# A change to a kernel

A Trainium2 kernel in raw Bass. Each change is traced through the code before it is run; then its result is given, and at the end why.

## The inputs

From the reference program:

~~~python
D_MODEL = 2048
BATCH = 1
SEQ = 256
DEPTH = 1
CTX_LEN = 256
GRID_W = 64
ATTN_HEADS = 8
ATTN_HEAD_DIM = 64
ATTN_VALUE_DIM = 2 * ATTN_HEAD_DIM
ATTN_WIDTH = ATTN_HEADS * ATTN_VALUE_DIM
QK_WIDTH = 2 * ATTN_HEADS * ATTN_HEAD_DIM
ROPE_THETA = 10000.0
Q_BLOCK = 128
POOL_WINDOWS = (2, 4, 8, 16)
POOL_GROUPS = len(POOL_WINDOWS)
POOL_WIDTH = D_MODEL // 2
POOL_GROUP_DIM = POOL_WIDTH // POOL_GROUPS
N_BRANCHES = 2
D_FF = 4 * D_MODEL
EPS = 1e-6
Q_OFF = 0
K_OFF = Q_OFF + QK_WIDTH
V_OFF = K_OFF + QK_WIDTH
P_OFF = V_OFF + ATTN_WIDTH
G_OFF = P_OFF + POOL_WIDTH
IN_WIDTH = G_OFF + N_BRANCHES * D_MODEL
DEPTH_2 = 2
N_MIXERS = 3
HEAD_DIM = 64
ROPE_DIM = HEAD_DIM // 4
ROPE_THETA_2 = 500000.0
NORM_EPS = 1e-5
A_HEADS = D_MODEL // HEAD_DIM
A_KV_HEADS = A_HEADS // 8
A_GROUP = A_HEADS // A_KV_HEADS
A_WIDTH = A_HEADS * HEAD_DIM
A_KV_WIDTH = A_KV_HEADS * HEAD_DIM
A_IN = 2 * A_WIDTH + 2 * A_KV_WIDTH
A_WINDOW = 128
A_QBLOCK = 128
B_HEADS = D_MODEL // HEAD_DIM
def setup_inputs(seed=0):
    out = dict(first_inputs(seed))
    for name, value in second_inputs(seed + 1).items():
        if name != "x":
            out[name + "_2"] = value
    return out
def setup_inputs(seed=0):
    import zlib
    import numpy as np
    out = dict(_drawn_inputs(seed))
    spreads = {}
    factors = {'q_norm_w': 4.414,
     'k_norm_w': 3.638,
     'lambda_q1': 8.0,
     'lambda_q2': 3.935,
     'norm_w_2': 8.0,
     'final_norm_w_2': 2.784,
     'a_sinks_2': 8.0,
     'b_cmp_k_pos_2': 8.0,
     'b_cmp_k_w1_2': 3.632,
     'b_cmp_k_w2_2': 3.637,
     'b_cmp_v_pos_2': 6.603}
    for name, (base, spread) in spreads.items():
        noise = np.random.default_rng([zlib.crc32(name.encode()), seed]).standard_normal(out[name].shape)
        drawn = base * np.exp(spread * noise) if base else spread * noise
        out[name] = __import__('jax').numpy.asarray(drawn.astype(out[name].dtype))
    for name, factor in factors.items():
        out[name] = (out[name] * factor).astype(out[name].dtype)
    return out
~~~

## The kernel

This version passes the check below. Parts that the changes do not touch are left out, as marked.

~~~python
from contextlib import ExitStack
import concourse.bass as bass
import concourse.mybir as mybir
import numpy as np
F32, F32R, I32 = mybir.dt.float32, mybir.dt.float32r, mybir.dt.int32
ACT = mybir.ActivationFunctionType
ALU = mybir.AluOpType
AX = mybir.AxisListType
P = 128
D = 2048
KT = D // P
NW = 512
UK = 4
L = 256
# ... lines 15 to 19 left out
HD = 64
# ... lines 21 to 30 left out
UNITS = _g = 0
for _name, _nu, _ng in PHASES:
    UNIT[_name], GROUP[_name] = UNITS, _g
    UNITS, _g = UNITS + _nu, _g + _ng
FRONT = [("u", 0), ("u", 1), ("k", 0), ("k", 1), ("q", 0), ("q", 1), ("v", 0), ("v", 1)]
FRONT_COLS = {"q": 0, "k": W1, "v": 2 * W1, "u": 3 * W1}
EARLY_CONDITIONS = {2: 2, 3: 2}
FRONT_CONDITIONS = ((0, 4, 0, 1, 1, 1, 1, 2), (1, 1, 1, 1, 1, 1, 1, 1), (1, 1, 1, 1, 1, 1, 0, 0))
COLUMNS_AT, LAST_COLUMNS_AT = 2, (7, 6, 6)
FRONT_SUMS = ((0, 0, 2, 0, 0, 0, 2, 2), (0, 0, 2, 2, 0, 0, 2, 2), (0, 0, 2, 2, 0, 0, 2, 2), (1, 1, 2, 2, 1, 1, 2, 0))
BY_BLOCK = [(b, rows) for b, (name, _) in enumerate(FRONT) for rows in range(2 if name in "kv" else 1)]
FRONT_PRODUCTS = [[(0, 0), (1, 0), (2, 0), (3, 0), (2, 1), (3, 1)] + BY_BLOCK[6:]] + 3 * [BY_BLOCK]
CONDITIONS1 = 8
# ... lines 44 to 50 stand in the diff
for _u in range(32):
    LOADED_BEHIND[_u + 2] += (CONDITIONS_AT[_u] if _u < 24 else 0) * ["mod"]
    LOADED_BEHIND[_u + 2] += (FRONT_SUMS[(_u + 1) // 8][(_u + 1) % 8] if _u < 31 else 0) * ["sum"]
for _name, _at in (("up", CONDITIONS_UP), ("wo", CONDITIONS_WO)):
    for _i in _at:
        LOADED_BEHIND[UNIT[_name] + _i] += ["sum"]
for _e in range(4):
    for _i in CONDITIONS_MLP[min(_e, 1)]:
        LOADED_BEHIND[UNIT["mlp"] + 16 * _e + _i] += ["sum"]
LOADS = CONDITIONS_FIRST * ["mod"]
for _u in range(UNITS):
    LOADS += ["plain"] + LOADED_BEHIND[_u]
LOAD_OF_UNIT = [n for n, kind in enumerate(LOADS) if kind == "plain"]
# ... lines 64 to 92 left out
def dit_kernel(nc, a, out):
    ctx = ExitStack()
    sb = lambda n, s, d=F32: ctx.enter_context(nc.sbuf_tensor(n, s, d))
    sem = lambda n: ctx.enter_context(nc.semaphore(n))
# ... lines 97 to 115 left out
    res, rows, big = arena[:, 0:4096], arena[:, 4096:8192], arena[:, 8192:16384]
    res3, rows3 = v3(res, D), v3(rows, D)
# ... lines 118 to 122 left out
    modcol = sb("modcol", [P, 64])
    scale_x, shift_x = sb("scale_x", [P, KT]), sb("shift_x", [P, KT])
    sel = sb("sel", [P, P + 2])
# ... lines 126 to 129 left out
    lam = sb("lam", [P, 8])
    m8, s8 = sb("m8", [P, 2, 8]), sb("s8", [P, 2, 8])
    ropc, rops = sb("ropc", [P, T, ROT]), sb("rops", [P, T, ROT])
    gate_b = sb("gate_b", [P, T, B_GATES])
    pos2 = sb("pos2", [P, T], I32)
    modrow1 = big[:, 0:512]
    mtmp = v3(big[:, 1024:2048], NW)
    vec1, vec2 = big[:, 2048:2176], big[:, 2176:2304]
    lamv = v3(big[:, 2304:2560], HD)
    qkw = v3(big[:, 2560:2688], HD)
    qkws = v3(big[:, 2688:2816], HD)
    rcos, rsin = v3(big[:, 2816:3200], HD), v3(big[:, 3200:3584], HD)
    posf, ang, angk, invf = (v3(big[:, 3584 + 16 * n:3600 + 16 * n], ROT) for n in range(4))
# ... lines 143 to 149 stand in the diff
    u_rows = v3(big[:, 6144:8192], W1)
    front_out = {("q", 0): qk6[:, 0:2], ("k", 0): qk6[:, 2:4], ("k", 1): qk6[:, 4:6], ("v", 0): v1[:, 0:2], ("v", 1): v1[:, 2:4],
                 ("u", 0): u_rows}
    gates = v3(big, 2 * D)
    dT = v3(res[:, 2048:4096], L)
    cflat = sb("cflat", [P, 2 * KT + 30])
    cvec = cflat[:, 0:2 * KT].rearrange("p (k c) -> p k c", c=2)
    band = rows[:, 2048:4096].rearrange("p (s g n) -> p s g n", s=2, g=4)
    poolw = big[:, 6144:8192].rearrange("p (g c n) -> p g c n", g=4, c=2)
    cosw, sinw = v3(tab[:, 0:384], HD), v3(tab[:, 384:768], HD)
    heads = v3(res[:, 0:2048], L)
    prob = v3(rows[:, 0:1024], NW)
    probT = rows[:, 1792:2304]
# ... lines 163 to 166 left out
    strips = osq
    upa, upb = v3(res[:, 0:1024], NW), v3(res[:, 1024:2048], NW)
# ... lines 169 to 200 left out
    ATTN["a"].update(
        qT=queries_of(qT_a), kT=(kT_a, kT_a), gate=qkv[:, 6144:7168], half=4 * [qkv[:, 7168:8192]], norm=qkv[:, 9216:9472],
# ... lines 203 to 207 left out
    ATTN["b"].update(
        qT=queries_of(qT_b), kT=(kTs, kTw), gate=qkv[:, 9216:10240], half=half_b, norm=tab[:, 384:640],
# ... lines 210 to 227 left out
    aux = ctx.enter_context(nc.psum_tensor("aux", [P, 2, NW], F32))
    aux_flat = aux[:, :, :].rearrange("p b n -> p (b n)")
# ... lines 230 to 238 left out
    silu_exp, modw_ready, strips_ready = sem("silu_exp"), sem("modw_ready"), sem("strips_ready")
    sumsq_ready, mean_ready, rstd_ready = sem("sumsq_ready"), sem("mean_ready"), sem("rstd_ready")
    normed = sem("normed")
    modcol_ready, modcol_taken = sem("modcol_ready"), sem("modcol_taken")
    modrow_ready, bias_in, c_in, rows_in = sem("modrow_ready"), sem("bias_in"), sem("c_in"), sem("rows_in")
    ctx_in, first_params_in, b_mod_in = sem("ctx_in"), sem("first_params_in"), sem("b_mod_in")
    cond_ready, lam_done, sin_arg, sin_done = sem("cond_ready"), sem("lam_done"), sem("sin_arg"), sem("sin_done")
    lam_sum, half_set = sem("lam_sum"), sem("half_set")
    pool_in, pooled, pooled_copied = sem("pool_in"), sem("pooled"), sem("pooled_copied")
    slab_ready, slab_turned, slabT_ready = sem("slab_ready"), sem("slab_turned"), sem("slabT_ready")
    scores1, max1, exp1, attn1 = sem("scores1"), sem("max1"), sem("exp1"), sem("attn1")
    attn_turned, attnT_ready, head_out, head_done = sem("attn_turned"), sem("attnT_ready"), sem("head_out"), sem("head_done")
# ... lines 251 to 256 stand in the diff
    x_in = [sem(f"x_in{n}") for n in range(4)]
    squared, res_done, norm_ready = (sem(n) for n in ("squared", "res_done", "norm_ready"))
    ctx_cond_ready, x_scaled = sem("ctx_cond_ready"), sem("x_scaled")
    zeroed, q_roped, sinks_set = sem("zeroed"), sem("q_roped"), sem("sinks_set")
    gT_ready, gates_turned = sem("gT_ready"), sem("gates_turned")
    weighted, final_act, final_dve = sem("weighted"), sem("final_act"), sem("final_dve")
    masks_in, roped, dup_ready, norm_set = (sem(n) for n in ("masks_in", "roped", "dup_ready", "norm_set"))
    flat_turned, flat_copied, norm_turned, norm_copied = (sem(n) for n in (
        "flat_turned", "flat_copied", "norm_turned", "norm_copied"))
    scored, topped, sink_set, exped, weighed, summed, round_summed, taken, gate_tanh, o_ready, o_hi = (sem(n) for n in (
        "scored", "topped", "sink_set", "exped", "weighed", "summed", "round_summed", "taken", "gate_tanh", "o_ready", "o_hi"))
    probs_turned = sem("probs_turned0"), sem("probs_turned1")
# ... lines 269 to 277 left out
        b, rows = FRONT_PRODUCTS[p // 12][p % 12]
# ... lines 279 to 281 left out
        (quarter, n) = divmod(p, 12)
        b, rows = FRONT_PRODUCTS[quarter][n]
# ... lines 284 to 304 left out
    def _(sp):
        count = {"load": 0, "plain": 0, "mod": 0, "sum": 0}
        def load(kind, src, width=NW):
# ... lines 308 to 310 left out
            if n >= 4:
# ... lines 312 to 314 left out
                elif before[-1] == "mod":
                    sp.wait_ge(cond_used, before.count("mod"))
                else:
                    sp.wait_ge(cond_summed, before.count("sum"))
# ... lines 319 to 355 left out
        for quarter in range(4):
# ... lines 357 to 391 left out
        for t, half, through, n in ((0, 0, final_act, 1), (0, 1, final_act, 2), (1, 0, final_dve, 1), (1, 1, final_act, 3)):
            cols = slice(half * W1, (half + 1) * W1)
# ... lines 394 to 397 left out
    def _(pool):
        pool.memset(neghalf[:, :], -0.5).then_inc(half_set, 1)
        first = [
            (sel[:, :], a["c_sel"]),
# ... lines 402 to 456 left out
        at = ATTN["a"]
# ... lines 458 to 484 left out
    def _(act):
# ... lines 486 to 488 left out
        def split_halves(first, n, i=None, per=0, loads=0):
            loads = loads or per
            for k, half in ((h // 2, h % 2) for h in range(first, first + n)):
                if k < UNITS:
                    n = LOAD_OF_UNIT[k]
                    if k == half == 0:
                        act.wait_ge(first_half_in, 16)
                    elif half == 0 or k == 0:
                        act.wait_ge(raw_in[n % 4], plus(16 * (n // 4 + 1), 4 * loads, i))
                    if k >= 2:
                        act.wait_ge(units_used, plus(2 * k - 3 + half, 2 * per, i))
                    on = slice(half * UK // 2, (half + 1) * UK // 2)
                    act.activation(whi[:, k % 2, on], raw[:, n % 4, on], ACT.Copy).then_inc(hi_ready, 1)
# ... lines 502 to 507 left out
        def build(g, k, dst, scale=None, shift=None, i=None, per=0):
# ... lines 509 to 511 left out
            if scale is None:
                act.activation(out2, v3(bank, L), ACT.Copy).then_inc(hi_rounded, 1)
            elif shift is None:
                for n in range(2):
                    ins = act.activation(dst[:, k + n, :], bank[:, n * L:(n + 1) * L], ACT.Copy, scale=scale(k + n))
                ins.then_inc(hi_rounded, 1)
            else:
# ... lines 519 to 524 left out
                act.activation(out2, v3(mtmp[:, g % 2, :], L), ACT.Copy).then_inc(hi_rounded, 1)
        act.dma_start(c_rows[0:16], a["c"].rearrange("(r n) -> r n", n=P)).then_inc(c_in, 16)
        act.dma_start(c_rows[16:32], a["c_ctx"].rearrange("(r n) -> r n", n=P)).then_inc(c_in, 16)
        act.dma_start(ident[:, :], a["c_ident"]).then_inc(c_in, 16)
        act.dma_start(vec1[0:96, :], a["b_mod"].rearrange("(r n) -> r n", n=P)).then_inc(b_mod_in, 16)
        act.wait_ge(half_set, 1)
        act.activation(m8[:, 0, :], neghalf[:, 0:8], ACT.Silu)
        act.wait_ge(setup_turned, 1)
        act.activation(cols1[:, 96:128], aux[:, 0, 0:32], ACT.Copy).then_inc(cols_ready, 1)
        act.wait_ge(cols_ready, 1)
        act.activation(silu_c[:, :, :].rearrange("p c k -> p (c k)"), cols1[:, 96:128], ACT.Silu).then_inc(silu_exp, 1)
        def first_squares(i):
            if i > 0:
                act.wait_ge(sumsq_ready, i)
            act.activation(junk, arena[:, i * D:(i + 1) * D], ACT.Square, accum_out=lam[:, 4 + i:5 + i]).then_inc(sumsq_ready, 1)
        def copy_front_condition(m):
# ... lines 541 to 546 stand in the diff
            dst = (xhi[:, 4 * quarter + 2 * pair:4 * quarter + 2 * pair + 2, :], chi[:, 2 * pair:2 * pair + 2, :])[rows]
            act.wait_ge(turned, n + 1)
            act.wait_ge((cond_ready, ctx_cond_ready)[rows], quarter + 1)
            if n >= 2:
                act.wait_ge(xt_ready, n - 1)
            if rows:
                act.wait_ge(units_used, 16 * quarter)
            for c in range(2):
                kt = 4 * quarter + 2 * pair + c
                ins = act.activation(mtmp[:, n % 2, c * L:(c + 1) * L], turn[:, n % 2, c * L:(c + 1) * L], ACT.Identity,
                                     scale=scale[:, kt:kt + 1], bias=shift[:, kt:kt + 1])
            link(ins)
            act.activation(dst, v3(mtmp[:, n % 2, :], L), ACT.Copy).then_inc(hi_rounded, 1)
# ... lines 560 to 567 left out
        def take_product(p):
            front_done(act, p)
            act.activation(front_destination(p), banks(p), ACT.Copy).then_inc(acc_freed, 1)
        copy_front_condition(0)
        act.wait_ge(setup_turned, 2)
        act.activation(cols1[:, 0:96], turn[:, 0, 0:96], ACT.Copy)
        act.activation(big[:, 2304:2688], turn[:, 1, 0:384], ACT.Copy)
        act.activation(sinks[:, :], turn[:, 1, 384:416], ACT.Copy)
        act.activation(cols2[:, :], turn[:, 0, P:P + V_END], ACT.Copy).then_inc(cols_ready, 1)
# ... lines 577 to 584 left out
        for quarter in range(4):
            for b in range(8):
# ... lines 587 to 600 left out
                if quarter < 3 and b == LAST_COLUMNS_AT[quarter]:
# ... lines 602 to 606 left out
                    take_product(products[-1])
                if (quarter, b) == (0, 1):
                    act.wait_ge(ctx_in, 16)
                    for i in range(T, 2 * T):
                        first_squares(i)
                if quarter and b == 1:
                    for n in range(2):
                        front_build(4 * quarter + 2 + n)
                if quarter in (1, 2) and b in (1, 5):
                    copy_front_condition(2 * (quarter + 1) + (b == 5))
                if quarter == 1 and b == 0:
                    act.wait_ge(lam_sum, 1)
                    act.activation(lam[:, 2:4], lam[:, 0:2], ACT.Exp).then_inc(lam_done, 1)
# ... lines 620 to 630 stand in the diff
            for d in range(2):
                ins = act.activation(dT[:, 2 * g + d, :], acc[:, 3, d * L:(d + 1) * L], ACT.Copy,
                                     scale=cols2[:, V_POOL + 2 * g + d:V_POOL + 2 * g + d + 1])
            ins.then_inc(y_ready, 1)
        def copy_head(h):
            act.wait_ge(head_turned, h + 1)
            act.activation(heads[:, h, :], aux[:, 1, 256:512], ACT.Copy, scale=cols2[:, V_SUBLN:V_SUBLN + 1]).then_inc(headT_ready, 1)
        def round_up(g):
            src = dT[:, 2 * g:2 * g + 2, :] if g < 4 else heads[:, 2 * g - 8:2 * g - 6, :]
            act.wait_ge(units_used, 2 * (UNIT["up"] - 4 + 2 * (g // 4) + 1) + 2)
            if g < 4:
                act.wait_ge(y_ready, g + 1)
            else:
                act.wait_ge(headT_ready, 2 * g - 6)
            act.activation(xhi[:, 2 * g:2 * g + 2, :], src, ACT.Copy).then_inc(up_hi, 1)
        for h in range(HEADS1):
            act.wait_ge(slab_turned, 1 + (h + 1))
            act.activation(slabT, aux_flat[:, 0:768], ACT.Copy).then_inc(slabT_ready, 1)
# ... lines 649 to 654 left out
            def copy_probs(t):
                act.wait_ge(attn_turned, plus(t + 1, T, h))
                act.activation(probT, aux[:, 0, :], ACT.Copy).then_inc(attnT_ready, 1)
            def copy_output(t):
                act.wait_ge(head_out, plus(t + 1, T, h))
                act.activation(orow[:, t, :], acc[:, 2, 0:VD], ACT.Copy).then_inc(head_sq, 1)
# ... lines 661 to 687 left out
        def round_total(b):
            act.wait_ge(cond_summed, SUM["gates"] + (4 * b + 4 if b < 4 else 32))
            if 0 < b < 4:
                act.wait_ge(modcol_ready, 1 + CONDITIONS1 + b)
            act.activation(total_halves(b)[0], total_of(b), ACT.Copy).then_inc(total_rounded, 1)
        u0 = UNIT["up"]
        for i in range(4):
            split(u0 + 4 * i + 2, 1)
            if i == 2:
                act.wait_ge(up_ready, 8)
                act.activation(ones[:, :], sel[:, 0:P], ACT.Copy).then_inc(ones_ready, 1)
# ... lines 699 to 712 left out
        def build_rows(g, t, k, dst):
# ... lines 714 to 721 left out
            act.activation(dst[:, k:k + 4, t * P:(t + 1) * P], v3(mtmp[:, g % 2, :], P), ACT.Copy).then_inc(hi_rounded, 1)
# ... lines 723 to 763 left out
        def quarter(e, u0, b0, loads=16):
            for g in range(4):
                split(u0 + 3 + 2 * g, 1, e, 16, loads)
                act.wait_ge(squared, plus(b0 - BUILD["hidden"] - 4 + 2 + g + 1, 4, e))
                act.activation(hhi[:, 2 * g:2 * g + 2, :], v3(hid4[:, g], L), ACT.Copy).then_inc(hi_rounded, 1)
# ... lines 769 to 796 left out
        def copy_turned(name):
            act.wait_ge(flat_turned, FLAT[name] + 1)
            act.activation(FLAT_TO[name], turn_flat, ACT.Copy).then_inc(flat_copied, 1)
        def copy_norm(n, at):
            act.wait_ge(norm_turned, n + 1)
            act.activation(at["norm"], aux[:, 1, 0:L], ACT.Copy).then_inc(norm_copied, 1)
        u0 = UNIT["a_in"]
        for g in range(5):
# ... lines 805 to 818 left out
            if g == 0:
                act.wait_ge(norm_ready, 1)
                scaled(kv_a, banks(0), ACT.Copy, norm).then_inc(acc_freed, 1)
            else:
                scaled(q2[:, :, (g - 1) * NW:g * NW], banks(g), ACT.Copy, norm_q).then_inc(acc_freed, 1)
        def attention(name):
# ... lines 825 to 842 left out
            def copy_probs(q):
# ... lines 844 to 847 left out
                act.activation(at["probT"][q % 2][:, 0:2 * keys], turn[:, 0, 0:2 * keys], ACT.Copy).then_inc(probsT_ready[0], 1)
                if name == "b":
                    act.wait_ge(probs_turned[1], s0 + q + 1)
                    act.activation(at["probT"][q % 2][:, 512:512 + 2 * keys], turn[:, 1, 0:2 * keys], ACT.Copy)\
                       .then_inc(probsT_ready[1], 1)
            def gate_tanhs(g):
                act.wait_ge(half_normed, 2 * (z0 + g) + 2)
                act.wait_ge(taken, r0 + 2 * g)
                act.activation(at["gate"], at["half"][g], ACT.Tanh).then_inc(gate_tanh, 1)
            def outputs(n):
                g, t = divmod(n, T)
                act.wait_ge(taken, r0 + n + 1)
                act.activation(ghi[:, 4 * g:4 * g + 4, t * P:(t + 1) * P], v3(at["o"][n], P), ACT.Copy).then_inc(o_hi, 1)
# ... lines 861 to 863 left out
            for q in range(ns + 3):
# ... lines 865 to 868 left out
                elif q == ns:
# ... lines 870 to 887 left out
        for n in range(4):
# ... lines 889 to 899 left out
            if n < 3:
                scaled(kv6[:, :, n * NW:(n + 1) * NW], banks(g0 + n), ACT.Copy, norm).then_inc(acc_freed, 1)
            else:
                act.activation(gT, banks(g0 + 3)[:, 0, 0:L], ACT.Copy).then_inc(gT_ready, 1)
        def step(kind, n):
            if kind == "turn":
                copy_turned(n)
            elif kind == "norm":
                copy_norm(n, ATTN["b"])
            elif kind == "hidden":
                act.wait_ge(hid_ready, n + 1)
                act.activation(hx, aux[HD:HD + 60, 0, 0:256], ACT.Copy).then_inc(gelu_x, 1)
                act.wait_ge(gelu_arg, n + 1)
                act.activation(hy, hy, ACT.Tanh, scale=0.7978845608028654).then_inc(gelu_tanh, 1)
            elif kind == "turn_hidden":
                act.wait_ge(hT_turned, n + 1)
                if n == 0:
                    act.activation(hT, v3(aux[:, 1, 0:120], 60), ACT.Copy).then_inc(hT_ready, 1)
                else:
                    for k in range(2):
                        src = aux[:, 1, k * 60:(k + 1) * 60].rearrange("p (g n) -> p g n", g=KVG)
                        ins = act.activation(hT_wide[:, k, :].rearrange("p (g h n) -> p g h n", g=KVG, h=HG),
                                             src.unsqueeze(2).to_broadcast([P, KVG, HG, NC]), ACT.Copy)
                    ins.then_inc(hT_ready, 1)
            elif kind == "out":
                act.wait_ge(cmp_out, n + 1)
                if n == 0:
                    for c in range(2):
                        on = slice(c * HD, (c + 1) * HD)
                        ins = act.activation(kc_pair[on, :, c, :], aux[on, 0, 0:60].rearrange("p (g n) -> p g n", g=KVG), ACT.Copy)
                    ins.then_inc(cmp_stored, 1)
                else:
                    act.activation(v_all, aux[0:HG * NC, 0, 0:256], ACT.Copy).then_inc(cmp_stored, 1)
        for u in range(16):
# ... lines 934 to 939 left out
            if u % 4 == 3:
                group_done(u0 + 13 + u)
                scaled(q2[:, :, u // 4 * NW:(u // 4 + 1) * NW], banks(g0 + u // 4), ACT.Copy, norm_q).then_inc(acc_freed, 1)
# ... lines 943 to 947 left out
        for t in range(T):
# ... lines 949 to 951 left out
            for half in range(t, 2):
                part = rows3[:, t, half * W1:(half + 1) * W1]
                act.activation(part, part, ACT.Copy, scale=rstd[:, t:t + 1]).then_inc(final_act, 1)
    @block.vector
    def _(dve):
        dve.sem_inc(modcol_taken, 1)
        link, looped = chained(dve, dve_chain)
        bc = lambda ap, shape: ap.to_broadcast(shape)
        def split_halves(first, n, i=None, per=0):
            for k, half in ((h // 2, h % 2) for h in range(first, first + n)):
                if k < UNITS:
                    on = slice(half * UK // 2, (half + 1) * UK // 2)
                    dve.wait_ge(hi_ready, plus(2 * k + 1 + half, 2 * per, i))
# ... lines 965 to 972 left out
        def build(g, k, hi, lo, scale=None, shift=False, i=None, per=0):
# ... lines 974 to 978 left out
            elif scale is None:
# ... lines 980 to 996 left out
        dve.tensor_copy(strips.rearrange("p (n k) -> p n k", k=4), ident[:, :].rearrange("p (k n) -> p n k", k=4))\
# ... lines 998 to 1006 left out
        mc = modcol[:, :].rearrange("p (s c) -> p c s", c=2)
# ... lines 1008 to 1025 left out
        def take_front_condition(m):
            quarter, shift = divmod(m, 2)
            at = (0 if shift else 32) + 8 * quarter
            dve.wait_ge(modcol_ready, 1 + m + 1)
            dve.tensor_reduce(modcol[:, at:at + 8].rearrange("p (s c) -> p s c", c=2),
                              aux[:, 1, 0:32].rearrange("p (s c k) -> p s c k", s=4, c=2), AX.X, ALU.add).then_inc(modcol_taken, 1)
            dve.wait_ge(modcol_taken, 1 + m + 1)
# ... lines 1033 to 1095 left out
        def sum_rows(total, c, k, tiles, i=None):
            n = LOAD_OF_SUM[c]
            if tiles[0] == 0:
                dve.wait_ge(raw_in[n % 4], plus(16 * (n // 4 + 1), 80, i))
            for kk in tiles:
                kt = UK * k + kk
                x = cflat[:, 2 * kt:2 * kt + 1]
                if kt == 0:
                    ins = dve.tensor_scalar(total, raw[:, n % 4, kk], x, None, ALU.mult)
                else:
                    ins = dve.scalar_tensor_tensor(total, raw[:, n % 4, kk], x, total, ALU.mult, ALU.add)
                if kk < UK - 1:
                    link(ins, i)
            if tiles[-1] == UK - 1:
# ... lines 1110 to 1119 stand in the diff
        first_mean(0)
        first_norm(0)
        take_front_condition(1)
        dve.wait_ge(cond_ready, 1)
        scale_rows(1)
        scale_rows(0)
        front_build(0)
        split_halves(0, 1)
        front_build(1)
        split_halves(1, 3)
        for quarter in range(4):
            for b in range(8):
                products = [12 * quarter + p for p, (c, _) in enumerate(FRONT_PRODUCTS[quarter]) if c == b]
                sums = FRONT_SUMS[quarter][b]
                if quarter < 3 and b == COLUMNS_AT + 1:
                    take_front_condition(2 * (quarter + 1))
                if (quarter, b) == (0, 2):
                    first_mean(T)
                    first_norm(T)
                    for n in range(2):
                        front_build(2 + n)
                norm_summed = sum_for_norm(min(sums, 1))
                if quarter and len(products) == 2:
                    add_product(products[0])
                if quarter < 3 and b == LAST_COLUMNS_AT[quarter]:
                    take_front_condition(2 * (quarter + 1) + 1)
                if (quarter, b) == (3, 7):
# ... lines 1147 to 1154 stand in the diff
                    for n in range(2):
                        front_build(4 + n)
                split(8 * quarter + b + 2, 1)
                if quarter:
                    add_product(products[-1])
                if quarter and b == 1:
                    for n in range(2):
                        front_build(4 * quarter + 2 + n)
                if quarter < 3 and b == LAST_COLUMNS_AT[quarter] and not early:
                    for n in range(2):
                        front_build(4 * (quarter + 1) + n)
                if quarter == 0 and b == 7:
                    tables()
# ... lines 1168 to 1179 left out
        def head(h, i, squares=True, last=False):
# ... lines 1181 to 1211 left out
            probabilities(1)
            if not last:
                finish_slab(i)
            split(u0 + 4, 1, h, 4)
            output(0)
            if last:
                for g in range(4):
                    low_up(g)
            split_halves(2 * (u0 + 5), 1, h, 4)
            output(1)
            if squares:
                dve.wait_ge(slab_turned, 1 + plus(2, 1, h))
                mean_squares(h + 2, i)
# ... lines 1225 to 1230 stand in the diff
            end()
        head(HEADS1 - 2, None, squares=False)
# ... lines 1233 to 1239 stand in the diff
        low_up(7)
        def add_condition(b):
            if b % 4 == 0:
                dve.wait_ge(bias_in, 16 * (b // 4 + 1))
            dve.wait_ge(modcol_ready, 1 + CONDITIONS1 + b + 1)
            part = (ga_b, gm_b)[b // 4][:, (b % 4) * NW:(b % 4 + 1) * NW]
            dve.tensor_tensor(part, aux[:, 1 if b < 4 else b % 2, :], part, ALU.add).then_inc(modcol_taken, 1)
        def build_mix(i):
            for g in (2 * i, 2 * i + 1):
                build(BUILD["mix"] + g, mix_tile(2 * g), ghi, glo, lambda k: 0.5)
        def low_total(b):
            hi, lo = total_halves(b)
            dve.wait_ge(total_rounded, IN_TWO_PARTS.index(b) + 1)
            dve.tensor_tensor(lo, total_of(b), hi.bitcast(F32), ALU.subtract).then_inc(total_ready, 1)
        def split_and_sum(u, c):
            for half in range(2):
                sum_rows(gate_sum[c // 4 % 2], SUM["gates"] + c, c % 4, (2 * half, 2 * half + 1))
                split_halves(2 * u + half, 1)
# ... lines 1258 to 1278 left out
        for n in range(4):
# ... lines 1280 to 1297 left out
            dve.wait_ge(modcol_taken, 1 + CONDITIONS1 + n + 1)
# ... lines 1299 to 1352 left out
        def split_with_condition(u, k, total, c0, e=None):
            for half in range(2):
                split_halves(2 * u + half, 1, e, 16)
                sum_rows(total, c0 + k, k, (2 * half, 2 * half + 1), e)
# ... lines 1357 to 1386 left out
        def quarter(e, u0, g0, b0, last=False, conditions=False):
# ... lines 1388 to 1392 left out
            for g in range(4):
# ... lines 1394 to 1412 left out
                elif g == 0:
                    split(u + 1, 1, e, 16)
            for n in range(4):
# ... lines 1416 to 1425 left out
                if last:
                    cols = slice(n * NW, (n + 1) * NW)
                    part = yacc[:, :, cols]
                    dve.wait_ge(modcol_taken, 1 + CONDITIONS1 + 8)
# ... lines 1430 to 1487 left out
        def attention(name):
# ... lines 1489 to 1493 left out
            def half_gate(m):
                g, c = divmod(m, 2)
                part = v3(at["half"][g], L)[:, 2 * c:2 * c + 2, :]
# ... lines 1497 to 1503 left out
            def gate(g):
                dve.wait_ge(gate_tanh, z0 + g + 1)
                link(dve.scalar_tensor_tensor(at["gate"], at["gate"], 1.0, at["half"][g], ALU.add, ALU.mult))
# ... lines 1507 to 1541 left out
            def outputs(n):
# ... lines 1543 to 1548 left out
                dve.tensor_tensor(v3(at["o"][n], P), v3(aux[:, n % 2, :], P), gate3[:, :, t * P:(t + 1) * P], ALU.mult)                   .then_inc(taken, 1)
# ... lines 1550 to 1555 left out
            def compressed_maxima(n):
# ... lines 1557 to 1559 left out
                if n >= 1:
                    dve.tensor_copy(cmp_pT, aux[0:HG * NC, n % 2, P:2 * P]).then_inc(cmp_pT_ready, 1)
                link(dve.tensor_tensor(sc, heads_cmp(aux[:, n % 2, 0:HG * NC]),
# ... lines 1563 to 1578 left out
            for q in range(ns + 4):
# ... lines 1580 to 1593 left out
                elif name == "b" and q == ns:
                    dve.wait_ge(cmp_scored, ROUNDS + 1)
                    dve.tensor_copy(cmp_pT, aux[0:HG * NC, 0, P:2 * P]).then_inc(cmp_pT_ready, 1)
# ... lines 1597 to 1600 left out
                elif q == ns:
# ... lines 1602 to 1631 left out
        def step(kind, n):
            if kind == "turn" and n in ("b_kc", "b_vc"):
# ... lines 1634 to 1636 left out
                for half in range(2):
                    on = slice(half * HD, (half + 1) * HD)
                    kc = kcT[on, :].rearrange("p (g c m two) -> p two m g c", g=KVG, c=16, two=2)[:, half]
# ... lines 1640 to 1644 left out
            elif kind == "turn" and n == "b_ks":
                dve.wait_ge(flat_turned, FLAT[n] + 1)
                twice(keys_of(4))
            elif kind == "hidden":
                dve.wait_ge(gelu_x, n + 1)
                link(dve.tensor_tensor(hx, aux[0:60, 0, 0:256], hx, ALU.add))
# ... lines 1651 to 1699 left out
    def _(pe):
        for signal, n in ((modcol_ready, 1), (slab_turned, 1)):
            pe.sem_inc(signal, n)
        def multiply(u, k, k_units, bank0, k_first=0, hi=xhi, lo=xlo, i=None, per=0, tiles=range(UK), used=True, tile=lambda kt: kt,
                     rows=range(T), rounded=None):
            for half in range(2):
                pair = [kk for kk in tiles if kk // 2 == half]
                if not pair:
                    continue
                if pair[0] % 2 == 0:
                    pe.wait_ge(hi_ready, plus(2 * u + 1 + half, 2 * per, i))
                if rounded is not None:
                    pe.wait_ge(hi_rounded, rounded)
                for x, w in ((hi, whi), (lo, whi), (hi, wlo)):
                    if w is wlo and pair[0] % 2 == 0:
                        pe.wait_ge(lo_ready, plus(2 * u + 1 + half, 2 * per, i))
# ... lines 1716 to 1727 left out
        both = x2[:, :, :, :].rearrange("p k c n -> p k (c n)")
# ... lines 1729 to 1753 left out
        def condition(c, k, bank):
            n = LOAD_OF_COND[c]
            pe.wait_ge(raw_in[n % 4], 16 * (n // 4 + 1))
            for kk in range(UK):
                kt = UK * k + kk
                mm = pe.matmul(bank[32 * kk:32 * (kk + 1), :], cflat[:, 2 * kt:2 * kt + 32], raw[:, n % 4, kk],
                               start=k == 0, stop=k == 3, tile_position=(0, 32 * kk))
            mm.then_inc(cond_used, 1)
        def front_condition(c):
            if c % 4 == 0:
                pe.wait_ge(modrow_ready, c // 4)
            condition(c, c % 4, aux[:, 0, :])
        def front_columns(m):
            pe.wait_ge(modrow_ready, m + 1)
            pe.wait_ge(modcol_taken, 1 + m)
# ... lines 1769 to 1780 stand in the diff
            if n >= 2:
                pe.wait_ge(xt_ready, n - 1)
            for k in range(2):
                for t in range(T):
                    kt = 4 * quarter + 2 * pair + k
                    mm = pe.transpose(turn[:, n % 2, k * L + t * P:k * L + (t + 1) * P], src[:, t, kt * P:(kt + 1) * P], ident[:, :])
            mm.then_inc(turned, 1)
        def turn_rows(name, src, pairs=range(8), i=None, per=0, ready=None):
            for g in pairs:
                n = (BUILD[name] if name in BUILD else name) + g
                if ready is not None:
                    ready(g)
# ... lines 1793 to 1821 left out
        pe.transpose(aux[:, 0, 0:32], c_rows, ident[0:32, 0:32]).then_inc(setup_turned, 1)
# ... lines 1823 to 1829 left out
        pe.matmul(turn[:, 1, 0:416], sel[0:1, 0:P], param_row, start=True, stop=True).then_inc(setup_turned, 1)
# ... lines 1831 to 1833 left out
        pe.wait_ge(strips_ready, 1)
        front_columns(0)
        front_condition(4)
        stay_busy(8)
        front_condition(5)
        stay_busy(10)
        front_condition(6)
        pe.wait_ge(normed, T)
        pe.wait_ge(cols_ready, 2)
        front_rows(0)
        front_rows(1)
        stay_busy(4)
        front_condition(7)
# ... lines 1847 to 1853 stand in the diff
                pe.wait_ge(acc_freed, p - 1)
            for part in range(2):
                hi, lo, k_first = (chi, clo, 0) if rows else (xhi, xlo, 4 * quarter)
                mm = multiply(u, 0, 1, 2 * (p % 2), k_first, hi, lo, tiles=(2 * part, 2 * part + 1), used=rows == shared,
                              rounded=4 * quarter + 2 * rows + part + 1)
            if shared and rows == 0:
                mm.then_inc(shared_done, 1)
            if (b, rows) == ((1, 0) if quarter else (3, 0)):
                if quarter == 0:
                    pe.wait_ge(normed, 2 * T)
                for n in range(2):
                    front_rows(4 * quarter + 2 + n)
            if quarter == rows == 0:
# ... lines 1867 to 1874 stand in the diff
                    front_rows(4 * (quarter + 1))
                    front_rows(4 * (quarter + 1) + 1)
# ... lines 1877 to 1883 stand in the diff
            elif rows == shared and b in (3, 4):
                pe.wait_ge(pool_in, 16)
                pe.wait_ge(acc_freed, 12 * quarter + 2)
                for n in range(2 * (b - 3), 2 * (b - 3) + 2):
                    if n >= 2:
                        pe.wait_ge(pooled_copied, n - 1)
                    else:
                        pe.wait_ge(xt_ready, BUILD["mix"])
                    for c in range(2):
                        s = 2 * n + c
                        for t in range(T):
                            mm = pe.matmul(turn[:, n % 2, c * L:(c + 1) * L], u_rows[:, t, s * P:(s + 1) * P], band[:, t, s // 2, :],
                                           start=t == 0, stop=t == T - 1)
                    mm.then_inc(pooled, 1)
        pe.wait_ge(pooled_copied, 4)
        u0, g0 = UNIT["att"], GROUP["att"]
        def turn_head(h):
# ... lines 1901 to 1906 stand in the diff
        def pool_product(g):
            if g == 0:
                pe.wait_ge(pool_in, 32)
                pe.wait_ge(acc_freed, g0)
            else:
                pe.wait_ge(y_ready, g)
            for d in range(2):
                for c in range(2):
                    mm = pe.matmul(acc[:, 3, d * L:(d + 1) * L], poolw[:, g, c, d * P:(d + 1) * P], dT[:, 2 * g + c, :],
                                   start=c == 0, stop=c == 1)
            mm.then_inc(y_done, 1)
        for h in range(HEADS1):
            def fill(k):
# ... lines 1920 to 1928 left out
            def turn_probs(t):
                pe.wait_ge(attn1, plus(t + 1, T, h))
                for k in range(4):
                    mm = pe.transpose(aux[:, 0, k * P:(k + 1) * P], prob[:, 0, k * P:(k + 1) * P], ident[:, :])
                mm.then_inc(attn_turned, 1)
            def output(t):
                pe.wait_ge(attnT_ready, plus(t + 1, T, h))
                pe.wait_ge(head_sq, 1 + plus(t, T, h))
                if h and t == 0:
                    pe.wait_ge(headT_ready, h)
                for k in range(4):
                    mm = pe.matmul(acc[:, 2, 0:VD], probT[:, k * P:(k + 1) * P], v1[:, k, h * VD:(h + 1) * VD],
                                   start=k == 0, stop=k == 3)
                mm.then_inc(head_out, 1)
# ... lines 1943 to 1951 stand in the diff
            if h < 4:
                pool_product(h)
            fill(1)
            turn_probs(0)
            if h:
                turn_head(h - 1)
            scores(1)
            fill(2)
            output(0)
            turn_probs(1)
            fill(3)
            output(1)
        pe.wait_ge(acc_freed, GROUP["up"])
        u0, g0 = UNIT["up"], GROUP["up"]
        def sum_rows(b):
            pe.wait_ge(modcol_taken, 1 + CONDITIONS1 + (b if b < 4 else b - 1))
            bank = 1 if b < 4 else b % 2
            if b not in IN_TWO_PARTS:
                pe.wait_ge(cond_summed, SUM["gates"] + 4 * b + 4)
                pe.matmul(aux[:, bank, :], sel[:, 0:P], total_of(b), start=True, stop=True).then_inc(modcol_ready, 1)
# ... lines 1972 to 1974 left out
            for n, part in enumerate(total_halves(b)):
                mm = pe.matmul(aux[:, bank, :], ones[:, :], part, start=n == 0, stop=n == 1)
            mm.then_inc(modcol_ready, 1)
# ... lines 1978 to 2054 left out
        def quarter(e, u0, g0, b0, last=False):
# ... lines 2056 to 2086 left out
        def turn_norm(n, at):
            pe.wait_ge(norm_set, n + 1)
            for t in range(T):
                mm = pe.matmul(aux[:, 1, t * P:(t + 1) * P], at["norm_w"][:, t, :], ident[:, :], start=True, stop=True)
# ... lines 2091 to 2106 left out
        def attention(name):
# ... lines 2108 to 2110 left out
            def fill(half):
                u, part = divmod(half, 2)
# ... lines 2113 to 2148 left out
            def outputs(q):
# ... lines 2150 to 2158 left out
                for k in range(t + 1):
                    for u in range(2 if name == "b" else 1):
# ... lines 2161 to 2164 left out
                        for c in range(2):
                            mm = pe.matmul(aux[c * HD:(c + 1) * HD, n % 2, to:to + w], at["v"](g, u, k),
                                           pT[:, 512 * c + o:512 * c + o + w], start=i == k == u == 0, stop=k == t,
                                           tile_position=(0, c * HD), skip_group_check=True)
                mm.then_inc(summed, 1)
            def compressed(n):
                bank = aux[:, (n + 1) % 2, :]
# ... lines 2172 to 2181 left out
            def compressed_outputs(n):
                pe.wait_ge(cmp_pT_ready, n + 1)
                pe.wait_ge(v_wide_ready, n // T + 1)
                for j in range(4):
                    mm = pe.matmul(aux[:, n % 2, j * P:(j + 1) * P], v_wide[:, j * P:(j + 1) * P], cmp_pT, start=False, stop=True,
# ... lines 2187 to 2201 left out
            for q in range(ns):
                n, i = divmod(q, slots)
                for half in range(at["halves"]):
                    fill(4 + at["halves"] * q + half)
# ... lines 2206 to 2227 left out
        through = lambda g: pe.wait_ge(acc_freed, GROUP["a_out"] + g // 2 + 1)
# ... lines 2229 to 2252 left out
        def step(kind, n):
# ... lines 2254 to 2258 left out
            elif kind == "norm":
                turn_norm(n, ATTN["b"])
            elif kind == "hidden":
                pe.wait_ge(blk_ready, n + 1)
                pe.wait_ge(cmp_w_in, 32 * (n + 1))
                for l in range(16):
                    at = l % 2 * HD
                    mm = pe.matmul(aux[at:at + 60, 0, 0:256], blkT[:, l].rearrange("p g c -> p (g c)"), w1c[:, l, :],
                                   start=l < 2, stop=l >= 14, tile_position=(0, at))
                mm.then_inc(hid_ready, 1)
            elif kind == "turn_hidden":
                pe.wait_ge(gelu_done, n + 1)
                for k in range(2):
                    mm = pe.transpose(aux[:, 1, k * 60:(k + 1) * 60], hz[:, k * P:(k + 1) * P], ident[0:60, 0:60])
                mm.then_inc(hT_turned, 1)
            elif kind == "out":
                pe.wait_ge(hT_ready, n + 1)
                if n == 0:
                    for c in range(2):
                        for k in range(2):
                            mm = pe.matmul(aux[c * HD:(c + 1) * HD, 0, 0:60], w2c[:, 0, k, :], hT[:, k, :], start=k == 0, stop=k == 1,
                                           tile_position=(0, c * HD))
                else:
                    for g in range(KVG):
                        for k in range(2):
                            mm = pe.matmul(aux[0:HG * NC, 0, g * HD:(g + 1) * HD],
# ... lines 2285 to 2305 left out
def shape_constants():
    f = np.float32
    sel = np.zeros((P, P + 2), f)
    sel[:, 0:P] = 1
    for c in range(2):
        sel[c::32, P + c] = 1
# ... lines 2312 to 2318 left out
    half = HD // 2
    inv = (f(10000.0) ** (-np.arange(0, half, 2, dtype=f) / f(half))).astype(f)
# ... lines 2321 to 2340 left out
    return {"c_ident": np.eye(P, dtype=f), "c_sel": sel, "c_band": np.ascontiguousarray(band),
# ... lines 2342 to 2369 left out
~~~

## The check

Each version is built for the chip and then run in the instruction-level simulator with its race detector on. The run must end, and the outputs must be finite and agree with the reference within bounds. A version can fail by a data race, a semaphore race, a deadlock, NaN or inf, wrong values, a read of memory that it has not written, or a refusal by the build. The simulator fills memory that was never written with NaN and refuses most reads of bytes that still belong to an earlier tile.

## Change 1, to the kernel above

~~~diff
--- before.py
+++ after.py
@@ -44,7 +44,7 @@
 CONDITIONS_FIRST = 8
 CONDITIONS_AT = [n for quarter in FRONT_CONDITIONS for n in quarter]
 SUM = {"norm": 0, "gates": 32, "mlp": 48}
-SUM_COLUMNS = {(0, 7): 0, (1, 3): 1, (1, 7): 2, (2, 3): 3, (2, 7): 4, (3, 2): 5, (3, 4): 6, (3, 7): 7}
+SUM_ROWS_AT, SUM_COLUMNS_AT = {(3, 1): 0, (3, 7): 1}, (3, 3)
 IN_TWO_PARTS = (0, 1, 4, 5, 6, 7)
 CONDITIONS_UP, CONDITIONS_WO, CONDITIONS_MLP = (1, 3, 5, 7, 9, 11, 13, 15), (2, 3, 5, 6, 7, 9, 10, 11), ((4, 6, 11, 13), (5, 7, 11, 13))
 LOADED_BEHIND = {u: [] for u in range(UNITS)}
@@ -143,7 +143,8 @@
     scale_ctx, shift_ctx = big[:, 3648:3664], big[:, 3664:3680]
     junk = big[:, 4096:6144]
     param_row = big[0:1, 512:928]
-    norm_sums = [res[:, 0:NW], rows[:, 0:NW]] + 3 * [res[:, 0:NW], res[:, NW:2 * NW]]
+    norm_sums = [res[:, 0:NW], rows[:, 0:NW], res[:, 4 * NW:5 * NW], res[:, 5 * NW:6 * NW],
+                 res[:, NW:2 * NW], rows[:, NW:2 * NW], res[:, 2 * NW:3 * NW], res[:, 3 * NW:4 * NW]]
     c_rows = big[0:32, 3744:3872]
     qk6 = v3(qkv[:, 0:6144], W1)
     v1 = v3(qkv[:, 6144:10240], W1)
@@ -251,6 +252,7 @@
     head_sq = sem("head_sq")
     total_rounded, total_ready, ones_ready = sem("total_rounded"), sem("total_ready"), sem("ones_ready")
     cond_summed, norm_columns, norm_taken = sem("cond_summed"), sem("norm_columns"), sem("norm_taken")
+    norm_folded, norm_rows_ready = sem("norm_folded"), sem("norm_rows_ready")
     y_done, y_ready, head_turned, headT_ready, up_hi, up_ready = (sem(n) for n in (
         "y_done", "y_ready", "head_turned", "headT_ready", "up_hi", "up_ready"))
     first_rows_done, first_rows_added = sem("first_rows_done"), sem("first_rows_added")
@@ -541,6 +543,10 @@
             act.wait_ge(cond_used, 4 * m + 4)
             act.wait_ge(modcol_ready, 1 + m)
             act.activation(modrow1, aux[:, 0, :], ACT.Copy).then_inc(modrow_ready, 1)
+        def copy_norm_rows(half):
+            act.wait_ge(norm_folded, half + 1)
+            act.wait_ge(norm_columns, half) if half else act.wait_ge(modcol_ready, 1 + CONDITIONS1)
+            act.activation(modrow1, aux[:, 0, :], ACT.Copy).then_inc(norm_rows_ready, 1)
         def front_build(n):
             quarter, rows, pair = n // 4, n // 2 % 2, n % 2
             scale, shift = ((scale_x, shift_x), (scale_ctx, shift_ctx))[rows]
@@ -620,11 +626,14 @@
                     act.wait_ge(sin_arg, 1)
                     act.activation(rops[:, :, :], ang, ACT.Sin)
                     act.activation(ropc[:, :, :], angk, ACT.Sin).then_inc(sin_done, 1)
+                if (quarter, b) == (3, 2):
+                    copy_norm_rows(0)
                 if quarter == 3 and b in (3, 4):
                     for n in range(2 * (b - 3), 2 * (b - 3) + 2):
                         act.wait_ge(pooled, n + 1)
                         act.activation(dT[:, 2 * n:2 * n + 2, :].rearrange("p k n -> p (k n)"), turn[:, n % 2, :], ACT.Copy)\
                            .then_inc(pooled_copied, 1)
+        copy_norm_rows(1)
         u0, g0 = UNIT["att"], GROUP["att"]
         def copy_pool(g):
             act.wait_ge(y_done, g + 1)
@@ -1110,10 +1119,13 @@
                 ins.then_inc(cond_summed, 1)
                 dve.wait_ge(cond_summed, plus(c + 1, 4, i))
         norm_summed = 0
+        def take_norm_columns(half):
+            dve.wait_ge(norm_columns, half + 1)
+            at = half * L
+            dve.tensor_copy(modcol[:, 32 * half:32 * half + 32].rearrange("p (g s c) -> p c g s", g=4, c=2)[:, 0],
+                            aux[:, 1, at:at + 32].rearrange("p (s c g) -> p c g s", s=4, c=2)[:, 0]).then_inc(norm_taken, 1)
         def sum_for_norm(count):
             for c in range(norm_summed, norm_summed + count):
-                if c >= 8 and c % 4 == 0:
-                    dve.wait_ge(norm_columns, c // 4 - 1)
                 sum_rows(norm_sums[c // 4], SUM["norm"] + c, c % 4, range(UK))
             return norm_summed + count
         take_front_condition(0)
@@ -1147,8 +1159,7 @@
                     dve.wait_ge(pooled, 4)
                     rotate(0, None, RMS["att1"] + 1)
                     finish_slab(None)
-                    dve.wait_ge(norm_columns, 8)
-                    dve.tensor_copy(modcol[:, :], aux[:, 1, 448:512]).then_inc(norm_taken, 1)
+                    take_norm_columns(0)
                 early = (quarter, b) == (0, 7)
                 norm_summed = sum_for_norm(max(sums - 1, 0))
                 if early:
@@ -1225,6 +1236,7 @@
             split_halves(2 * (u0 + 5) + 1, 1, h, 4)
         dve.wait_ge(slab_turned, 2)
         mean_squares(1, None)
+        take_norm_columns(1)
         with dve.Fori(0, HEADS1 - 2) as h:
             end = looped(14, HEADS1 - 2)
             head(h, h)
@@ -1233,7 +1245,7 @@
         head(HEADS1 - 1, None, squares=False, last=True)
         for g in range(4, 7):
             low_up(g)
-        dve.wait_ge(norm_taken, 1)
+        dve.wait_ge(norm_taken, 2)
         link(dve.tensor_tensor(scale_x[:, :], mc[:, 0, 16:32], cols1[:, 64:80], ALU.add))
         link(dve.scalar_tensor_tensor(scale_x[:, :], scale_x[:, :], 1.0, cols2[:, V_NORM2:V_NORM2 + KT], ALU.add, ALU.mult))
         dve.tensor_tensor(shift_x[:, :], mc[:, 0, 0:16], cols1[:, 48:64], ALU.add).then_inc(cond_ready, 1)
@@ -1769,12 +1781,19 @@
             for s in range(4):
                 mm = pe.transpose(aux[:, 1, 8 * s:8 * s + P], modrow1[:, s * P:(s + 1) * P], strips)
             mm.then_inc(modcol_ready, 1)
-        def norm_column(g, columns):
-            pe.wait_ge(cond_summed, 4 * g + 4)
-            pe.wait_ge(modcol_taken, 1 + columns)
+        def fold_norm_sums(half):
+            pe.wait_ge(cond_summed, 16 * (half + 1))
+            pe.wait_ge(norm_rows_ready, 1) if half else pe.wait_ge(modrow_ready, CONDITIONS1)
+            for g in range(4):
+                mm = pe.matmul(aux[32 * g:32 * (g + 1), 0, :], sel[:, 0:32], norm_sums[4 * half + g], start=True, stop=True,
+                               tile_position=(0, 32 * g))
+            mm.then_inc(norm_folded, 1)
+        def norm_columns_of(half):
+            pe.wait_ge(norm_rows_ready, half + 1)
+            pe.wait_ge(modcol_taken, 1 + CONDITIONS1)
             for s in range(4):
-                at = 448 + 8 * g + 2 * s
-                mm = pe.matmul(aux[:, 1, at:at + 2], norm_sums[g][:, s * P:(s + 1) * P], sel[:, 0:2], start=True, stop=True)
+                at = half * L + 8 * s
+                mm = pe.transpose(aux[:, 1, at:at + P], modrow1[:, s * P:(s + 1) * P], strips)
             mm.then_inc(norm_columns, 1)
         def front_rows(n):
             quarter, src, pair = n // 4, (res3, rows3)[n // 2 % 2], n % 2
@@ -1847,7 +1866,7 @@
         stay_busy(5)
         front_columns(1)
         stay_busy(22)
-        next_condition, columns = 8, 2
+        next_condition = 8
         for p, (quarter, (b, rows)) in enumerate((q, x) for q in range(4) for x in FRONT_PRODUCTS[q]):
             shared, u = FRONT[b][0] in "kv", 8 * quarter + b
             if p >= 2:
@@ -1867,8 +1886,10 @@
                 for _ in range(EARLY_CONDITIONS.get(b, 0)):
                     front_condition(next_condition)
                     next_condition += 1
-            if rows == 0 and (quarter, b) in SUM_COLUMNS:
-                norm_column(SUM_COLUMNS[quarter, b], columns)
+            if rows == 0 and (quarter, b) in SUM_ROWS_AT:
+                fold_norm_sums(SUM_ROWS_AT[quarter, b])
+            if rows == 0 and (quarter, b) == SUM_COLUMNS_AT:
+                norm_columns_of(0)
             if quarter < 3:
                 if (b, rows) == (LAST_COLUMNS_AT[quarter], 0):
                     front_columns(2 * (quarter + 1) + 1)
@@ -1877,7 +1898,6 @@
                 if rows == shared:
                     if b == COLUMNS_AT:
                         front_columns(2 * (quarter + 1))
-                    columns = 2 * (quarter + 1) + (b >= COLUMNS_AT) + (b >= LAST_COLUMNS_AT[quarter])
                     for _ in range(FRONT_CONDITIONS[quarter][b] if (quarter, b) != (0, 1) else 0):
                         front_condition(next_condition)
                         next_condition += 1
@@ -1901,6 +1921,8 @@
             pe.wait_ge(head_done, h + 1)
             if h:
                 pe.wait_ge(headT_ready, h)
+            else:
+                pe.wait_ge(norm_taken, 2)
             for t in range(T):
                 mm = pe.transpose(aux[:, 1, 256 + t * P:256 + (t + 1) * P], orow[:, t, :], ident[:, :])
             mm.then_inc(head_turned, 1)
@@ -1943,9 +1965,12 @@
             pe.wait_ge(slab_ready, h + 1)
             if h == 0:
                 pe.wait_ge(norm_taken, 1)
+                pe.wait_ge(norm_rows_ready, 2)
             for s in range(6):
                 mm = pe.transpose(aux_flat[:, s * P:(s + 1) * P], slab[:, s, :], ident[:, :])
             mm.then_inc(slab_turned, 1)
+            if h == 0:
+                norm_columns_of(1)
             fill(0)
             pe.wait_ge(slabT_ready, h + 1)
             scores(0)
~~~

### Trace

1. The diff, hunk by hunk.
- `SUM_COLUMNS` becomes `SUM_ROWS_AT` ((3,1), (3,7)) and `SUM_COLUMNS_AT` (3,3).
- `norm_sums` gets eight distinct 512-column pieces of `res` and `rows`.
- Semaphores `norm_folded` and `norm_rows_ready` are added.
- ACT: `copy_norm_rows` copies aux bank 0 to `modrow1`, at (3,2) and after the quarter loop.
- DVE: `take_norm_columns` copies aux bank 1 to `modcol`. The `norm_columns` wait in `sum_for_norm` goes.
- DVE: half 0 is taken at (3,7) and half 1 before the head loop. The later wait becomes `norm_taken` 2.
- PE: `fold_norm_sums` writes aux bank 0 and `norm_columns_of` writes aux bank 1. The `columns` counter goes.
- PE: `turn_head(0)` waits for `norm_taken` 2. Head 0's slab turn also waits for `norm_rows_ready` 2 and is followed by `norm_columns_of(1)`.

2. Are the eight sums free when first written? `FRONT_SUMS` puts c=0 at (0,2), 4 at (0,7), 8 at (1,3), 12 at (1,7), 16 at (2,3), 20 at (2,7), 24 at (3,2), 28 at (3,4), and c=31 at (3,6), 32 in all. `front_rows` of quarter q reads columns 512q to 512q+511 of each 2048-column row tile. Group 2 (res 2048:2560) belongs to quarter 0, and group 3 (res 2560:3072) and group 4 (res 512:1024) to quarter 1. Group 5 (rows 512:1024) is quarter 1's context, turned at (1,1). Group 6 is quarter 2's x, and group 7 (res 1536:2048) is quarter 3's x, turned at (2,6). Each front build precedes the overwrite on DVE, after ACT's `turned` wait. Every sum starts with a `kt == 0` multiply only for c%4==0, so the initial write covers all of its bytes. No early overwrite appears.

3. Are the sums overwritten before the fold? `dT` aliases res 2048:4096, so its n=0 and n=1 pieces cover groups 2 and 3. ACT writes them at (3,3), after `pooled`. PE folds half 0 at (3,1), before the pooling matmuls, and the Trainium skill's TensorE page states that matmuls complete in program order. `heads` (res 0:2048) and `prob` (rows 0:1024) are written only after PE's later attention work. Half 1 is folded at (3,7). These aliases are ordered.

4. Does dropping the wait on reused sums matter? The old pieces were reused for c 8 onward. All eight are now distinct, so the removed wait has nothing left to protect.

5. Is the fold legal and correct? `sel[:, 0:32]` is ones, K is 128, the output is 32 partitions by 512 floats, and `tile_position=(0, 32 * g)` matches the output partition. Each quadrant has its own start. After four folds all 128 partitions of bank 0 are written. `modrow1` row 32g+n holds group g's total.

6. Is the column arithmetic right? `strips` maps source partition 32g+n to column 4n+g. Successive transposes begin at 8s, so the first eight columns of each survive: 0 to 31 relative to `at`. The take chooses c=0, thus n=0, and reads 8s+g. It writes `modcol` at 32·half+8g+2s. For group 4·half+g and chunk s, `mc[:,0]` wants index 2·(16·half+4g+s), the same number. The last value, half 1, g=3, s=3, goes to 62. Odd columns keep old values, but the printed consumers read `mc[:, 0]`. Values agree.

7. Do `modrow1` and bank 0 hand over safely? Fold 0 waits for `modrow_ready` 8, the last condition copy. Copy 0 waits for `norm_folded` 1 and `modcol_ready` 9, so the last front transpose has read `modrow1`. Fold 1 waits for `norm_rows_ready` 1, and copy 1 waits for `norm_folded` 2 and `norm_columns` 1. The slab turn waits for `norm_rows_ready` 2 before it rewrites bank 0. The chain closes.

8. Can this stop? Fold 0 needs `cond_summed` 16, given at (2,2). `norm_columns_of(0)` at (3,3) needs ACT's copy at (3,2), which needs only PE's fold at (3,1). Fold 1 needs 32, given at (3,6). DVE's take at (3,7) needs `norm_columns` 1. Head 0's turn then needs `norm_taken` 1 and ACT's second copy. DVE's last take needs `norm_columns` 2, issued before any wait on head 0's attention. No cycle is visible.

9. Are `strips` intact for half 1? They alias `osq`, whose other uses are in left-out lines. DVE takes half 1 before `head(h, h)`, which suits a buffer for output squares. The printed lines show no earlier writer.

10. What shares bank 1 with half 1? PE at h=0 runs the six slab transposes into `aux_flat[:, 0:768]`, which is bank 0 whole and bank 1 columns 0:256. `mm.then_inc(slab_turned, 1)` raises the count from 1 to 2. PE next runs `norm_columns_of(1)`: outputs at 256+8s, so bank 1 columns 256:408 on all 128 partitions. Its waits are `norm_rows_ready` 2 and `modcol_taken` 9, both already met. Meanwhile ACT does `act.wait_ge(slab_turned, 1 + (h + 1))`, also 2, then `act.activation(slabT, aux_flat[:, 0:768], ACT.Copy)`, which reads bank 1 columns 0:256.

11. Is there an ordering line between them? PE's `pe.wait_ge(slabT_ready, h + 1)` stands after `norm_columns_of(1)` and `fill(0)`. ACT does not wait for `norm_columns` 2. Neither direction is ordered. The bytes are disjoint, yet the Trainium skill's PSUM page states that a TensorE write and a ScalarE read in one bank and quadrant collide even at disjoint columns, and asks for guards by bank. The replaced code guarded exactly this: columns 448:512 waited through `columns` for DVE's read of columns 0:32.

12. The half-1 take adds another pair. After `norm_columns` 2, DVE reads bank 1 columns 256:288 while ACT's slab copy may still be reading bank 1. No line orders these either, and the same page counts reads against reads. The `norm_taken` 2 wait in `turn_head(0)` covers only the later turn, which comes at h=1.

13. Weighing: arithmetic, aliases and progress hold on the printed lines. The unordered pair in bank 1 at head 0 exists on every run. A race detector that tracks PSUM banks should report it before any output is compared. The remaining doubt is whether disjoint columns of one bank are judged as a conflict. The expected first failure is the bank conflict.

Verdict before the run: it fails with a data race (chance of passing: 23 in 100).

### Result

The version failed with a data race.

~~~text
PsumBankConflict: PSUM bank conflict (core 0): Activation READ(aux) and the earlier PE WRITE(aux) both use PSUM bank 7, partitions 0-31, and nothing orders them: the earlier instruction is PE instruction #1467 and engine Activation is only synchronized with PE instructions through #1463.
Prior Instruction I-9811 :  PE Matmult out=[dt.float32@aux_set+792:[[1024, 128], [1, 128]]] in=[dt.float32@osq_set:[[128, 128], [1, 128]], dt.float32@arena_set+8576:[[16384, 128], [1, 128]]] start_tensor_calc=True stop_tensor_calc=True is_transpose=True tile_size=(128, 128) tile_position=(0, 0)  update:S[norm_columns]++1
Current Instruction I-1448 : ACT Activation wait:S[slab_turned]>=2 out=[dt.float32@arena_set+6400:[[16384, 128], [1, 768]]] in=[dt.float32@aux_set:[[1024, 128], [1, 768]], 0, 1, 0] func=ActivationFunctionType.Copy  update:S[slabT_ready]++1
~~~

## Trying a fix

Steps 10 to 12 hold. PE #1467 is the last transpose of `norm_columns_of(1)` (+792 = 512 + 256 + 24); I-1448 is ACT's `slabT` copy, released at `slab_turned` 2. Producing and taking half 1 before head 0's slab turn orders the DVE read too.

~~~diff
--- before.py
+++ after.py
@@ -1235,7 +1235,7 @@
                 mean_squares(h + 2, i)
             split_halves(2 * (u0 + 5) + 1, 1, h, 4)
+        take_norm_columns(1)
         dve.wait_ge(slab_turned, 2)
         mean_squares(1, None)
-        take_norm_columns(1)
         with dve.Fori(0, HEADS1 - 2) as h:
             end = looped(14, HEADS1 - 2)
@@ -1966,10 +1966,9 @@
             if h == 0:
                 pe.wait_ge(norm_taken, 1)
-                pe.wait_ge(norm_rows_ready, 2)
+                norm_columns_of(1)
+                pe.wait_ge(norm_taken, 2)
             for s in range(6):
                 mm = pe.transpose(aux_flat[:, s * P:(s + 1) * P], slab[:, s, :], ident[:, :])
             mm.then_inc(slab_turned, 1)
-            if h == 0:
-                norm_columns_of(1)
             fill(0)
             pe.wait_ge(slabT_ready, h + 1)
~~~

PE writes half 1 after `norm_taken` 1 and turns the slab only after `norm_taken` 2, so ACT's copy follows both bank 1 accesses. The take now precedes DVE's wait for `slab_turned` 2, which avoids a cycle. `norm_columns_of` still waits for `norm_rows_ready` 2, guarding bank 0. Remaining risks are a left-out DVE wait before the take and a hidden alias of `osq` or `modrow1`; neither looks likely. Chance of passing: 80 in 100.

The patched version passed the check.

The run confirms that both reported sides are now ordered; it was not made on a chip. The patch cures the fault. It gives up the possible overlap of ACT's slab copy with DVE's take. Both moves ran together, so neither is proven alone. The `pe.wait_ge(norm_taken, 2)` in `turn_head` is now redundant and may go. The forecast's remarks on `osq` and on a left-out DVE wait were guesses at lines not printed.

## Why change 1 failed

The deciding rule is the one on the Trainium skill's PSUM page: two engines may not use one bank and quadrant unordered, even at disjoint columns. In the earlier kernel every norm column was written and taken before head 0's slab turn, which waited for `norm_taken` 1.

A chip would be harmed when the accesses overlap: the page measured `PSUM_COLLISION` and wrong reads for TensorE writes against ScalarE reads. This kernel was not run there.

The trace in hindsight. The verdict before the run was right. Steps 10 and 11 decided it and hold. The result settles step 13's doubt: disjoint columns of one bank are reported.

Recounted: columns 256:408, all 32 sums, `cond_summed` 16 at (2,2) and 32 at (3,6), last `modcol` index 62.

Step 12's second pair, DVE's take against ACT's slab copy, is real by the same rule but not named in the message. The patched version orders it with `pe.wait_ge(norm_taken, 2)` ahead of head 0's slab transposes.

Step 11 is inexact in one sentence. The old wait through `columns` ordered PE's norm columns after DVE's condition reads. PE issued its norm columns before head 0's slab transposes, so ACT's wait for `slab_turned` 2 kept them apart from ACT's slab copy; the wait for `norm_taken` 1 did the same for DVE's take. Step 4 is inexact too: in the old list `res[:, NW:2 * NW]` was first written at c 12, so groups 2 and 4 to 7 reused a piece and group 3 did not. Its conclusion stands. Step 8 says that ACT's copy at (3,2) needs only the fold; it also waits for `modcol_ready` 9, which PE gives at (2,6), so no cycle arises.

Step 9 rested on left-out lines about `osq`. The patched version reads `strips` for half 1 before head 0's slab turn, earlier than change 1 did, so its pass does not settle step 9 for change 1's own order. Step 2's place (2,6) for quarter 3's turn follows from printed lines: `front_rows(4 * (quarter + 1))` stands under `if (b, rows) == (LAST_COLUMNS_AT[quarter], 0)`, and `LAST_COLUMNS_AT[2]` is 6.

To carry over. When a PE write into a shared PSUM bank is moved behind the increment that releases another engine's read of that bank, check that the write and the read are still ordered one way or the other: either the reader's wait covers the new write, or the write waits for the read to finish. Judge this by bank and quadrant rather than by columns. Check the new write's own consumer against that reader as well.
